# A change to a kernel

A Trainium2 kernel in raw Bass. Each change is traced through the code before it is run; then its result is given, and at the end why.

## The inputs

From the reference program:

~~~python
D_MODEL = 1024
BATCH = 1
SEQ = 512
DEPTH = 1
N_META = 16
N_HEADS = 8
HEAD_DIM = 128
ATTN_WIDTH = N_HEADS * HEAD_DIM
N_IDX_HEADS = 8
IDX_DIM = 64
TOPK_MAX = 256
CONV_WIDTH = D_MODEL
CONV_K = 3
D_FF = ((8 * D_MODEL // 3 + 255) // 256) * 256
Q_BLOCK = 128
EPS = 1e-6
IDX_SCALE = (N_IDX_HEADS ** -0.5) * (IDX_DIM ** -0.5)
_PROJ_SIZES = [ATTN_WIDTH, ATTN_WIDTH, ATTN_WIDTH,
               N_IDX_HEADS * IDX_DIM, IDX_DIM, N_IDX_HEADS,
               CONV_WIDTH, CONV_WIDTH, CONV_WIDTH,
               D_MODEL, D_MODEL]
PROJ_WIDTH = int(sum(_PROJ_SIZES))
PROJ_SPLITS = [int(s) for s in np.cumsum(_PROJ_SIZES)[:-1]]
CHUNK = 64
MIX = D_MODEL
W_LRU = MIX // 2
LRU_BLOCKS = 8
LRU_BW = W_LRU // LRU_BLOCKS
LRU_C = 8.0
CONV_A = 4
SB_HEADS = 4
SB_DH = MIX // 4 // SB_HEADS
SB_W = SB_HEADS * SB_DH
DF_HEADS = 4
DF_DV = MIX // 4 // DF_HEADS
DF_DQK = DF_DV // 2
DF_W = DF_HEADS * DF_DV
D_FF_2 = ((8 * D_MODEL // 3 + 255) // 256) * 256
CONV_FF = 3
def setup_inputs(seed=0):
    out = dict(first_inputs(seed))
    for name, value in second_inputs(seed + 1).items():
        if name != "x":
            out[name + "_2"] = value
    return out
def setup_inputs(seed=0):
    import zlib
    import numpy as np
    out = dict(_drawn_inputs(seed))
    spreads = {}
    factors = {'norm_ffn_g': 3.501,
     'norm1_g_2': 3.212,
     'conv_a_b_2': 8.476,
     'b_rgate_2': 35.903,
     'b_igate_2': 33.338,
     'lam_k1_2': 8.0,
     'subln_g_2': 28.665,
     'norm2_g_2': 11.413,
     'conv_ff_b_2': 23.593,
     'final_g_2': 22.953}
    for name, (base, spread) in spreads.items():
        noise = np.random.default_rng([zlib.crc32(name.encode()), seed]).standard_normal(out[name].shape)
        drawn = base * np.exp(spread * noise) if base else spread * noise
        out[name] = __import__('jax').numpy.asarray(drawn.astype(out[name].dtype))
    for name, factor in factors.items():
        out[name] = (out[name] * factor).astype(out[name].dtype)
    return out
~~~

## The kernel

This version passes the check below. Parts that the changes do not touch are left out, as marked.

~~~python
from contextlib import ExitStack
import numpy as np
import concourse.bass as bass
from concourse import mybir
F32 = mybir.dt.float32
F32R = mybir.dt.float32r
I32 = mybir.dt.int32
ALU = mybir.AluOpType
ACT = mybir.ActivationFunctionType
AX = mybir.AxisListType
P = 128
D = 1024
KC = D // P
T = 512
META = 16
N = T + META
HALF = N // 2
CONV_AT = META - 4
CONV_HALF = (N - CONV_AT) // 2
BANK = 512
QB = T // P
HEADS = 8
IDX_HEADS, IDX_DIM = 8, 64
# ... lines 24 to 29 left out
FF = 2816
FFC = FF // P
# ... lines 32 to 41 left out
C_Q, C_K, C_V, C_QI, C_KI, C_CU, C_CB, C_CC, C_GA, C_GB = 0, 1024, 2048, 3072, 3584, 3656, 4680, 5704, 6728, 7752
# ... lines 43 to 48 left out
FIRST, COUNT, OWNER, LETGO = {}, {}, {}, {}
# ... lines 50 to 52 left out
    FIRST[_name], COUNT[_name], OWNER[_name] = _p, _count, _owner
# ... lines 54 to 62 left out
SLOTS = 4
# ... lines 64 to 77 left out
V_MIX, V_CW, V_FFN, V_FIN, V_N1, V_CAW, V_CAB, V_BR, V_BI, V_LAM, V_N2, V_FIN2, V_ROWS = 0, 8, 32, 40, 48, 56, 72, 76, 80, 84, 88, 96, 104
def two_blocks(nc, x, meta_tokens, norm_mix_g, w_in, w_attn_out, conv_w, w_conv_out, w_out, norm_ffn_g, w_gate,
# ... lines 80 to 82 left out
    with ExitStack() as ctx:
        def sem(name):
            return ctx.enter_context(nc.semaphore(name))
        top = [(nc.sbuf_base + 255) // 256 * 256]
        def region(nbytes):
            at = top[0]
            top[0] += (nbytes + 63) // 64 * 64
            return [at, top[0]]
        def place(reg, name, shape, dt=F32):
            nbytes = int(np.prod(shape[1:])) * 4
            t = nc.alloc_sbuf_tensor_at(name, shape, dt, offset=reg[0])
            reg[0] += (nbytes + 31) // 32 * 32
            assert reg[0] <= reg[1], (name, reg)
            return t
        def again(reg, start):
            return [start, reg[1]]
        def solo(name, shape, dt=F32):
# ... lines 100 to 102 left out
        RAW = place(r_weights, "RAW", [P, SLOTS, KC, P])
        WH = place(r_weights, "WH", [P, SLOTS, KC, P], F32R)
        WL = place(again(r_weights, w0), "WL", [P, SLOTS, KC, P], F32R)
        ident = solo("ident", [P, P])
        ones = solo("ones", [P, P])
# ... lines 108 to 111 left out
        VEC = solo("VEC", [P, 3, P])
        eps_t = solo("eps_t", [P, 1])
        zero_t = solo("zero_t", [P, 1])
# ... lines 115 to 119 left out
        RS = solo("RS", [P, 2])
        RINV = solo("RINV", [P, 4])
        small = solo("small", [P, 128])
# ... lines 123 to 128 left out
        XH = place(r_a, "XH", [P, KC, N], F32R)
        XL = place(r_a, "XL", [P, KC, N], F32R)
# ... lines 131 to 141 left out
        V = place(r_b, "V", [P, 5, D])
        rb2 = again(r_b, b0)
        XR = place(rb2, "XR", [P, QB, D])
        XM = place(rb2, "XM", [META, D])
        VR = place(rb2, "VR", [P, 3, P])
        rb3 = again(r_b, b0)
        BH = place(rb3, "BH", [P, KC, T], F32R)
        BL = place(rb3, "BL", [P, KC, T], F32R)
        PT2_AT = b0 + 2 * 4 * KC * T
        PT2 = place(again(r_b, PT2_AT), "PT2", [P, 2, T])
        rb4 = again(r_b, b0)
        OUT = place(rb4, "OUT", [P, QB, D])
# ... lines 154 to 166 stand in the diff
        SQK = place(rx3, "SQK", [P, 4, T])
        DQK = place(rx3, "DQK", [P, 4, T])
# ... lines 169 to 174 stand in the diff
        g0 = r_g[0]
        GA = place(r_g, "GA", [P, KC, T])
        rg2 = again(r_g, g0)
        QI = place(rg2, "QI", [P, 4, T])
        KI = place(rg2, "KI", [P, N])
        WIT = place(rg2, "WIT", [P, N])
        rg3 = again(r_g, g0)
        V2 = place(rg3, "V2", [P, QB, 512])
        GY = place(rg3, "GY", [P, 4, T])
        HG = place(again(r_g, g0), "HG", [P, KC, T])
        r_s = region(4 * QB * (PADS + N))
        s0 = r_s[0]
        S = place(r_s, "S", [P, QB, PADS + N])
        rs2 = again(r_s, s0)
        rs3 = again(r_s, s0)
        RF = place(rs3, "RF", [P, T])
        BIAS = place(rs3, "BIAS", [P, 2, T])
        rs2 = again(r_s, s0 + 4 * T)
        WR = place(rs2, "WR", [P, 2, 4, P])
# ... lines 194 to 204 stand in the diff
        rt3 = again(r_t, t0)
        LT = place(rt3, "LT", [P, 2, N])
        CT = place(rt3, "CT", [P, 2, T])
        PT = place(rt3, "PT", [P, 2, 5 * P])
        QS = place(rt3, "QS", [P, 2, P])
        YS = place(rt3, "YS", [P, 2, P])
        rt4 = again(r_t, t0)
# ... lines 212 to 214 left out
        rt9 = again(r_t, t0)
# ... lines 216 to 229 left out
        PS = ctx.enter_context(nc.psum_tensor("PS", [P, 8, BANK], F32))
        PJ = PS[:, 0:4, :].rearrange("p (s h) n -> p s h n", s=2)
        PX, PB = PS[:, 4:6, :], PS[:, 6:8, :]
        PB6, PB7 = PS[:, 6, :], PS[:, 7, :]
# ... lines 234 to 240 left out
        DF_S = PS[:, 4:8, :]
        DF_T = [PS[:, 2, :], PS[:, 3, :]]
        OC_TURN = [PS[:, 5, :], PS[:, 6, :]]
        WO2_BANKS = [PS[:, b, :] for b in (3, 6, 4, 7)]
        SCALED = [PX[:, 0, :], PX[:, 1, :], PB6, PB7]
        PX_flat = PX[:, :, :].rearrange("p a n -> p (a n)")
        h_scratch = nc.dram_tensor("h_scratch", (P, KC, T), F32).ap()
        raw_loaded = [sem(f"raw_loaded{i}") for i in range(SLOTS)]
        w_hi = sem("w_hi")
        w_ready = sem("w_ready")
        pool_seen = sem("pool_seen")
        dve_seen, act_seen = sem("dve_seen"), sem("act_seen")
        panel_done = sem("panel_done")
        freed = {"act": sem("freed_act"), "dve": sem("freed_dve")}
# ... lines 255 to 269 stand in the diff
        fin_ms = sem("fin_ms")
        gate_scaled, silu_ready, taps_done = sem("gate_scaled"), sem("silu_ready"), sem("taps_done")
        a_hi, a_lo = sem("a_hi"), sem("a_lo")
        b_hi, b_lo = sem("b_hi"), sem("b_lo")
        h_stored, h_loaded = sem("h_stored"), sem("h_loaded")
        ki_ready, ki_twin = sem("ki_ready"), sem("ki_twin")
# ... lines 276 to 305 left out
        block = ctx.enter_context(nc.Block())
        def pick(t, i):
            return t[:, bass.ds(i, 1)].rearrange("p o n -> p (o n)")
        def bank_of(name, i):
            p = FIRST[name] + i
# ... lines 311 to 316 stand in the diff
            return U[:, bass.ds(c, 1), CONV_AT:N].rearrange("p o (a n) -> p (o a) n", a=2)
        A_USE, B_USE = {}, {}
        for _use, _pieces in ((A_USE, [("mix", KC), ("conv", KC), ("mixed", KC), ("act0", 8), ("act1", 8), ("act2", 6), ("m2", 7),
                                       ("ff0", 8), ("ff1", 8), ("ff2", 6)]),
                              (B_USE, [("y", KC), ("ffn", KC), ("n1", KC), ("n2", KC)])):
            _b = 0
            for _n_, _c in _pieces:
                _use[_n_] = _b
                _b += _c
        M2 = {piece: A_USE["m2"] + i + 1 for i, piece in enumerate(["lru", "df0", "df1", "sb0", "sb1", "sb2", "sb3"])}
# ... lines 327 to 340 stand in the diff
                rows(at, 0, v.rearrange("(c p) -> c p", p=P), KC)
            rows(V_CW, 0, conv_w.rearrange("o j (c p) -> (o j c) p", p=P), 3 * KC)
            rows(V_CAW, 0, conv_a_w.rearrange("o j (c p) -> (o j c) p", p=P), 4 * 4)
            taps = conv_ff_w.rearrange("o j (c p) -> (o j c) p", p=P)
            rows(0, 1, taps[0:4 * FFC], 4 * FFC)
            rows(0, 2, taps[4 * FFC:6 * FFC], 2 * FFC)
            rows(2 * FFC, 2, flat(conv_ff_b), 2 * FFC)
            for h in range(2):
# ... lines 349 to 361 stand in the diff
                        load((first + j) % SLOTS, src(i, j), first - SLOTS + 1 + j + i * SLOTS)
            def columns(w, c0, width=P):
                return lambda i, j: w[:, bass.ds(i * (4 * width) + (c0 + j * width), width)]
            def pairs(wa, ca, wb, cb):
                return lambda i, j: (wa if j % 2 == 0 else wb)[:, bass.ds(i * (2 * P) + ((ca if j % 2 == 0 else cb) + j // 2 * P), P)]
            def gate_up(name, wa, ca, wb, cb, g):
                c0, n = GROUPS[g]
                run(FIRST[name], n // 2, pairs(wa, ca + c0 * P, wb, cb + c0 * P))
# ... lines 370 to 378 stand in the diff
            with sp.Fori(0, 2) as i:
                for j in range(12):
                    c0 = (C_CB, C_GA, C_GB)[j % 3]
                    load((FIRST["gates"] + j) % SLOTS, w1[:, bass.ds(i * (4 * P) + (c0 + j // 3 * P), P)],
                         FIRST["gates"] + j - SLOTS + 1 + i * 12)
            for name, w in (("co", w_conv_out), ("ao", w_attn_out), ("wo", w_out)):
                run(FIRST[name], 2, columns(w[0], 0))
                if name == "co":
                    sp.wait_ge(h_stored, 16)
                    sp.wait_ge(a_lo, A_USE["conv"] + KC)
                    sp.dma_start(H[:], h_scratch).then_inc(h_loaded, 16)
# ... lines 390 to 402 left out
            for j in range(COUNT["wo2a"]):
                p = FIRST["wo2a"] + j
                load(p % SLOTS, w_out_2[0][0:512, j * P:(j + 1) * P], p - SLOTS + 1)
                sp.dma_start(RAW[:, p % SLOTS, 4:M2_KC], w_out_2[0][768:D, j * P:(j + 1) * P].rearrange("(k p) c -> p k c", p=P)).then_inc(
# ... lines 407 to 413 left out
            for b in range(QB):
                sp.wait_ge((out_ready, out_ready_dve)[b % 2], b // 2 + 1)
                sp.dma_start(out[0, b * P:(b + 1) * P, :], OUT[:, b]).then_inc(stored, 16)
            sp.wait_ge(stored, 16 * QB)
        @block.gpsimd
        def _(pool):
            pool.memset(ident[:], 0.0).then_inc(const_step, 1)
            pool.memset(ones[:], 1.0).then_inc(const_step, 1)
            pool.memset(hide[:], 0.0).then_inc(const_step, 1)
            pool.memset(eps_t[:], EPS).then_inc(const_step, 1)
            pool.memset(zero_t[:], 0.0).then_inc(const_step, 1)
            pool.memset(eps2_t[:], EPS * EPS).then_inc(const_step, 1)
            pool.memset(unseen[:], 0.0).then_inc(const_step, 1)
            pool.memset(nones[:], -1.0).then_inc(const_step, 1)
            pool.wait_ge(const_step, 8)
# ... lines 429 to 438 left out
            def split(slot, loaded, p, kc):
                pool.wait_ge(raw_loaded[slot], loaded)
                pool.sem_inc(pool_seen, 1)
                nc.gpsimd.tensor_scalar(WH[:, slot, 0:kc], RAW[:, slot, 0:kc], 1.0, 1.0, ALU.mult, ALU.mult).then_inc(w_hi, 1)
                pool.wait_ge(w_hi, p + 1)
                nc.gpsimd.tensor_tensor(WL[:, slot, 0:kc], RAW[:, slot, 0:kc], WH[:, slot, 0:kc].bitcast(F32), ALU.subtract).then_inc(w_ready, 1)
            def splits(first, last, kc=KC, twice=0):
                turns = (last - first) // SLOTS
                with pool.Fori(0, turns) as i:
                    for j in range(SLOTS):
                        p = first + j
# ... lines 450 to 456 stand in the diff
                p = FIRST["wo2a"] + j
                split(p % SLOTS, 16 * (p // SLOTS + 1 + j // SLOTS + 1), p, M2_KC)
            splits(FIRST["wo2b"], FIRST["gv0"] + 2, twice=2)
            pool.sem_inc(ss_added["n2"], 1)
            pool.memset(SS[:], 0.0).then_inc(ss_added["n2"], 1)
            for c in range(KC):
                pool.wait_ge(sq_ready["n2"], c + 1)
                pool.wait_ge(ss_added["n2"], c + 2)
                nc.gpsimd.tensor_tensor(SS[:], SS[:], T1[:, c % 4], ALU.add).then_inc(ss_added["n2"], 1)
            splits(FIRST["gv0"] + 2, FIRST["ed2"], twice=2)
            splits(FIRST["ed2"], PANELS, GROUPS[2][1], twice=2)
        @block.tensor
        def _(pe):
            mm = nc.tensor.matmul
# ... lines 471 to 474 left out
            def panel(name, i, at, rhs, ready, wide=0, rows=P, kc=KC, ks=None, owner=None, fresh=False):
                s, w_at = slot_of(name, i), weights_of(name, i)
                rh, rl = rhs
                ks = range(kc) if ks is None else ks
                if ks[0] == 0:
                    pe.wait_ge(w_ready, at + (FIRST[name] + 1))
                    who = owner or OWNER[name]
                    if owner is None:
                        back = 3 if name in FOUR_DEEP and not fresh else 1
                        pe.wait_ge(freed[who], at + (LETGO[name][who] - back))
                parts = [(WH, rh), (WL, rh), (WH, rl)]
                last = None
                for k in ks:
                    for n, (w, a) in enumerate(parts):
                        if ready is not None and n == 0 and k == kc - 1:
                            pe.wait_ge(a_hi if ready[0] is a_lo else b_hi, ready[1] + k + 1)
                        elif ready is not None and (n == 0 or n == 2 and k == kc - 1):
                            pe.wait_ge(ready[0], ready[1] + k + 1)
                        st, sp_ = k == 0 and n == 0, k == kc - 1 and n == 2
                        if wide:
                            for h in range(2):
                                last = mm(PJ[0:rows, s, h, 0:wide], w[:, w_at, k, 0:rows], a[:, k, h * wide:(h + 1) * wide], start=st, stop=sp_)
                        else:
                            last = mm(bank_of(name, i)[0:rows], w[:, w_at, k, 0:rows], a[:, k, :], start=st, stop=sp_)
                if ks[-1] == kc - 1:
                    last.then_inc(panel_done, 1)
# ... lines 501 to 507 left out
            def stage(name, rhs, ready, late=0, sums=None, then=None, together=False, kc=KC, **kw):
# ... lines 509 to 533 left out
                turns = (COUNT[name] - first) // SLOTS
                if turns == 1:
                    for j in range(SLOTS):
                        panel(name, first + j, first + j, rhs, ready, kc=kc, fresh=fresh and first == 0 and j < 2, **kw)
                elif turns:
                    assert not fresh or first
                    with pe.Fori(0, turns) as i:
                        for j in range(SLOTS):
                            panel(name, j, i * SLOTS + (first + j), rhs, ready, kc=kc, **kw)
            def late_sum(name):
                pe.wait_ge(ss_added[name], KC + 2)
                mm(PX[:, 0, 0:T], ones[:], SS[:], start=True, stop=True).then_inc(ss_summed[name], 1)
            a_wide = (XH[:, :, :], XL[:, :, :])
            a_x = (XH[:, :, META:N], XL[:, :, META:N])
# ... lines 548 to 573 stand in the diff
                last = nc.tensor.transpose(PB6[:, b * 8:b * 8 + 8], WIT[64:72, META + b * P:META + (b + 1) * P], ident[64:72, 64:72])
            last.then_inc(wq_done, 1)
            def index_product(n):
                b, h = n // IDX_HEADS, n % IDX_HEADS
                r = 64 * (h % 2)
                if n >= 2:
# ... lines 580 to 582 left out
                last = mm(dst[:, 0:min(EXT[b], BANK)], lhs, KI[r:r + 64, 0:min(EXT[b], BANK)], start=True, stop=True)
                if EXT[b] > BANK:
                    last = mm(dst[:, BANK:EXT[b]], lhs, KI[r:r + 64, BANK:EXT[b]], start=True, stop=True)
# ... lines 586 to 597 left out
            pe.wait_ge(relu_done, QB * IDX_HEADS)
            def v_panel(par, c):
                panel("v", par, c, a_wide, mix, wide=HALF)
            def v_turn(par, c):
# ... lines 602 to 605 left out
                nc.tensor.transpose(PX[0:META, 1, 0:P], VTT[:, par, T:N], ident[:]).then_inc(v_turned, 1)
# ... lines 607 to 626 left out
            def turn_p(i, r, u):
# ... lines 628 to 632 left out
                nc.tensor.transpose(TAIL_P[0:META, 0:P], LT[:, u % 2, (b + 1) * P:EXT[b]], ident[:]).then_inc(p_turned, 1)
            def pv(i, r, u):
                j, b = units[u]
                at = bass.ds(i * (4 * P) + (2 * r + j) * P, P)
# ... lines 637 to 642 left out
            def turn_y(i, r, u):
                pe.wait_ge(ys_ready, i * (2 * NU) + (r * NU + u + 2))
                pe.wait_ge(y_ready, i * (2 * NU) + (r * NU + u + 1))
                nc.tensor.transpose(TURNED_Y[:, 0:P], YS[:, u % 2], ident[:]).then_inc(y_turned, 1)
# ... lines 647 to 672 left out
            n1 = (b_lo, B_USE["n1"])
            def between_sums():
                pe.wait_ge(ss_added["n1"], KC + 2)
                mm(PX[:, 0, 0:T], ones[:], SS[:], start=True, stop=True)
                mm(PX[:, 1, 0:T], ones[:], SSB[:], start=True, stop=True).then_inc(ss_summed["n1"], 1)
            stage("xa", b_t, n1, late=1, then=between_sums)
            pe.wait_ge(small_loaded, 16 * (6 + 4))
            pe.wait_ge(rt_ready["n1"], 2)
            for c in range(COUNT["dqk"]):
# ... lines 682 to 685 left out
                for g in range(2):
                    mm(RGATE[g], WR[:, g, c, :], XC[:, c, :], start=True, stop=True).then_inc(rg_done, 1)
# ... lines 688 to 789 left out
            def last_rows(j, b, k):
# ... lines 791 to 795 left out
                if k == 1:
                    last.then_inc(panel_done if b == 3 else wo2_out, 1)
# ... lines 798 to 801 left out
            pe.wait_ge(a_lo, M2["lru"])
# ... lines 803 to 816 left out
            for j in range(COUNT["wo2b"]):
                pe.wait_ge(w_ready, FIRST["wo2b"] + j + 1)
                if j == 0:
                    for b in range(4):
                        last_rows(0, b, 0)
                    pe.wait_ge(a_lo, M2["sb3"])
# ... lines 823 to 834 left out
            pe.wait_ge(ss_added["fin2"], KC + 2)
            for b in range(QB):
                last = mm(PB6[:, b:b + 1], SS[:, b * P:(b + 1) * P], ones[:, 0:1], start=b == 0, stop=True, skip_group_check=True)
            last.then_inc(ss_summed["fin2"], 1)
            pe.wait_ge(hg_ready, KC)
            for b in range(QB):
                if b == 3:
                    pe.wait_ge(out_ready, 1)
                for k in range(KC):
                    last = nc.tensor.transpose(OUT_BANKS[b][:, k // 4, k % 4 * P:(k % 4 + 1) * P], HG[:, k, b * P:(b + 1) * P], ident[:])
                last.then_inc(out_turned, 1)
        @block.scalar
        def _(act):
# ... lines 848 to 875 stand in the diff
                act.wait_ge(panel_done, at + (FIRST[name] + 1))
            after("ki", 0)
            go(cols(KI[0:64, :], N), PJ[0:64, 0, :, 0:HALF], ACT.Copy).then_inc(ki_ready, 1)
            go(cols(WIT[64:72, :], N), PJ[64:72, 0, :, 0:HALF], ACT.Copy).then_inc(freed["act"], 1)
            act.wait_ge(ki_ready, 1)
            act.dma_start(KI[64:128, :], KI[0:64, :]).then_inc(ki_twin, 16)
            def copies(name, dst, wide=False):
                with act.Fori(0, COUNT[name] // 2) as i:
                    for j in range(2):
                        s = slot_of(name, j)
                        after(name, i * 2 + j)
                        if wide:
                            go(cols(dst(i * 2 + j), N), PJ[:, s, :, 0:HALF], ACT.Copy).then_inc(freed["act"], 1)
                        else:
                            go(dst(i * 2 + j), PJ[:, s, 0, :], ACT.Copy).then_inc(freed["act"], 1)
            copies("qi", lambda c: pick(QI, c))
            per_half = QB * IDX_HEADS // (2 * COUNT["q"])
            for h in range(2 * COUNT["q"]):
# ... lines 894 to 899 left out
                if h % 2 == 1:
                    after("q", h // 2)
                    go(QT[:, h // 2], PJ[:, slot_of("q", h // 2), 0, :], ACT.Copy).then_inc(freed["act"], 1)
            copies("k", lambda c: pick(KT, c), wide=True)
            def v_copy(par, c):
                after("v", c)
                go(cols(VTT[:, par, :], N), PJ[:, slot_of("v", par), :, 0:HALF], ACT.Copy).then_inc(freed["act"], 1)
            def v_values(c):
                act.wait_ge(v_turned, c + 1)
                at = bass.ds(c * P, P)
                go(V[:, 0:4, at], PX[:, 0, :].rearrange("p (t d) -> p t d", t=4), ACT.Copy)
                go(V[0:META, 4, at], PX[0:META, 1, 0:P], ACT.Copy).then_inc(v_ready, 1)
# ... lines 912 to 922 left out
            go(small[:, 4:8], small[:, 0:4], ACT.Exp, scale=-1.0).then_inc(cl_exp, 1)
            act.wait_ge(lam_sum, 1)
            go(small[:, 42:44], small[:, 40:42], ACT.Exp).then_inc(lam_e, 1)
            with act.Fori(0, COUNT["cu"] // 2) as i:
                for j in range(2):
                    after("cu", i * 2 + j)
                    go(conv_cols(i * 2 + j), PJ[:, slot_of("cu", j), :, 0:CONV_HALF], ACT.Copy).then_inc(freed["act"], 1)
            units = [(j, b) for j in range(2) for b in range(QB)]
            NU = len(units)
            act.wait_ge(h_stored, 16)
            act.wait_ge(p_padded, 1)
            with act.Fori(0, 4) as i:
                def stage_q(u):
# ... lines 936 to 939 left out
                    go(QS[:, u % 2], QT[:, bass.ds(i * 2 + j, 1), b * P:(b + 1) * P].rearrange("p o n -> p (o n)"),
                       ACT.Copy, scale=ATT_SCALE).then_inc(qs_ready, 1)
                stage_q(0)
                stage_q(1)
                for s in range(NU + 4):
                    j = s // 2
                    if s % 2 == 1 and j < 6 and j % 3 != 0:
                        act.wait_ge(panel_done, i * 6 + (FIRST["gates"] + j + 1))
                        go(pick(GA if j % 3 == 1 else GB, i * 2 + j // 3), PJ[:, slot_of("gates", j), 0, :],
                           ACT.Tanh, scale=0.5).then_inc(freed["act"], 1)
                    if 0 <= s - 3 < NU:
                        u = s - 3
                        act.wait_ge(y_turned, i * NU + (u + 1))
                        act.sem_inc(act_seen, 1)
                        go(QT[:, bass.ds(i * 2 + units[u][0], 1), units[u][1] * P:(units[u][1] + 1) * P].rearrange("p o n -> p (o n)"),
                           TURNED_Y[:, 0:P], ACT.Copy).then_inc(y_ready, 1)
                    if 0 <= s - 1 < NU:
# ... lines 957 to 960 left out
                        go(PT[0:META, u % 2, 4 * P:5 * P], TAIL_P[0:META, 0:P], ACT.Copy).then_inc(pt_ready, 1)
                    if s < NU:
                        b = units[s][1]
                        act.wait_ge(max_ready, i * NU + (s + 1))
                        go(LT[:, s % 2, 0:EXT[b]], LT[:, s % 2, 0:EXT[b]], ACT.Exp, bias=NMX[:, s % 2:s % 2 + 1],
                           accum_out=RS[:, s % 2:s % 2 + 1]).then_inc(exp_done, 1)
                    if s + 2 < NU:
                        stage_q(s + 2)
            act.wait_ge(panel_done, FIRST["co"])
            act.wait_ge(freed["dve"], LETGO["co"]["dve"])
            for k in range(KC):
                go(AH[:, k], U[:, k, META:N], ACT.Copy).then_inc(a_hi, 1)
            act.wait_ge(y_ready, 1 + HEADS * QB)
            for k in range(KC):
                go(BH[:, k], QT[:, k], ACT.Copy).then_inc(b_hi, 1)
# ... lines 976 to 980 left out
            with act.Fori(0, 4) as i:
                for j in range(2):
                    act.wait_ge(mixed_ready, i * 2 + (j + 1))
                    go(pick(AH, i * 2 + j), pick(GB, i * 2 + j), ACT.Copy).then_inc(a_hi, 1)
# ... lines 985 to 1030 left out
            def df_exp_of(u):
                E = (DF_UNITS[u][1] + 1) * P
                act.wait_ge(df_max, u + 1)
                for m in range(2):
                    at = 2 * (u % 4) + m
# ... lines 1036 to 1047 left out
            for c in range(4):
                act.wait_ge(freed["dve"], LETGO["xa"]["dve"] + c + 1)
                go(XC[:, c], XA[:, c, 3:T + 3], ACT.Identity, bias=VEC[:, 0, V_CAB + c:V_CAB + c + 1],
                   scale=VEC[:, 0, V_CAW + 12 + c:V_CAW + 13 + c]).then_inc(xc_base, 1)
            def decays(c):
# ... lines 1053 to 1063 left out
                go(A2[:, c % 2], RP[:, c], ACT.Square).then_inc(lru_a, 1)
            def gelu_square(h):
                act.wait_ge(freed["dve"], LETGO["ya"]["dve"] + 2 * h + 2)
                go(GY[:, 2 * h:2 * h + 2], YA[:, 2 * h:2 * h + 2], ACT.Square, scale=GELU_ROOT).then_inc(gelu_sq, 1)
# ... lines 1068 to 1070 left out
            go(TH[:], TH[:], ACT.Sqrt, scale=0.25).then_inc(lru_root, 1)
            def sb_decline(n):
# ... lines 1073 to 1078 left out
                go(x, x, ACT.Exp, scale=-1.0).then_inc(act_step, 1)
            def sb_log(n):
                x = SBX[:, n % 2]
                act.wait_ge(act_step, 2 * n + 2)
                go(x, x, ACT.Ln, bias=ones[:, 0:1]).then_inc(sb_ln, 1)
# ... lines 1084 to 1086 left out
            def sb_hi(n):
                r, c = 64 * (n % 2), n // 2
                act.wait_ge(sb_pv, n + 1)
                go(AH[r:r + 64, 6 + c], SB_SET[n % 2][r:r + 64, 0:T], ACT.Copy).then_inc(a_hi, 1)
# ... lines 1091 to 1094 left out
            for d in range(1, DF_PAIRS + 1):
# ... lines 1096 to 1108 left out
                if d in (5, 7):
                    h = d // 2 - 2
                    act.wait_ge(gelu_in, h + 1)
                    go(GY[:, 2 * h:2 * h + 2], GY[:, 2 * h:2 * h + 2], ACT.Tanh, scale=GELU_C).then_inc(gelu_t, 1)
            act.wait_ge(oc_sq, len(DF_UNITS))
            go(small[:, 80:96], small[:, 64:80], ACT.Sqrt, bias=eps_t[:], scale=1.0 / 64).then_inc(oc_root, 1)
            act.wait_ge(outa_ready, 1)
            go(AH[:, 0:4], XC[:], ACT.Copy).then_inc(a_hi, 1)
            for c in range(2):
                act.wait_ge(oc_turned, c + 1)
                go(AH[:, 4 + c], OC_TURN[c], ACT.Identity, bias=zero_t[:], scale=GSUB[:]).then_inc(a_hi, 1)
# ... lines 1120 to 1128 left out
            for o in range(KC):
# ... lines 1130 to 1133 left out
                go(BH[:, o], H[:, o], ACT.Identity, bias=zero_t[:], scale=VEC[:, 0, V_N2 + o:V_N2 + o + 1]).then_inc(b_hi, 1)
                act.wait_ge(ss_added["n2"], max(o - 1, 1))
                go(T1[:, o % 4], H[:, o], ACT.Square).then_inc(sq_ready["n2"], 1)
            root("n2")
            for g, (c0, n) in enumerate(GROUPS):
                name = f"gv{g}"
                with act.Fori(0, n // 2) as i:
                    for j in range(2):
                        q = i * 2 + j
                        for m in range(2):
                            act.wait_ge(freed["dve"], i * 4 + (LETGO[name]["dve"] + 2 * j + m + 1))
                            act.sem_inc(act_seen, 1)
                            go(T1[:, 2 * j + m], SCALED[2 * j + m], ACT.Identity,
                               bias=VEC[:, 2, bass.ds(q + (2 * FFC + FFC * m + c0), 1)],
                               scale=VEC[:, 2, bass.ds(q + (FFC * m + c0), 1)]).then_inc(conv_base, 1)
                            if m == 0:
                                act.wait_ge(taps_done, i * 4 + (2 * c0 + 2 * j + 1))
                                go(SG[:, j], T1[:, 2 * j], ACT.Tanh, scale=0.5).then_inc(tanh_ready, 1)
                        act.wait_ge(ff_step, q + (FFC + c0 + 1))
                        act.sem_inc(act_seen, 1)
                        go(pick(AH, q), T2[:, j], ACT.Copy).then_inc(a_hi, 1)
            feed("fin2", "ed2", None, None, None)
            act.wait_ge(ss_summed["fin2"], 1)
            go(small[:, 112:116], PB6[:, 0:QB], ACT.Sqrt, bias=eps_t[:], scale=1.0 / D).then_inc(rt_ready["fin2"], 1)
            act.wait_ge(rstd_ready["fin2"], 1)
            for b in (0, 2):
                act.wait_ge(out_turned, b + 1)
                go(OUT[:, b], OUT_BANKS[b].rearrange("p a n -> p (a n)"), ACT.Identity, bias=zero_t[:],
                   scale=small[:, 116 + b:117 + b]).then_inc(out_ready, 1)
        @block.vector
        def _(dve):
            ts, tt, stt = nc.vector.tensor_scalar, nc.vector.tensor_tensor, nc.vector.scalar_tensor_tensor
            for e, credit in ((freed["dve"], CREDIT), (logits_ready, 1), (ys_ready, 1)):
                dve.sem_inc(e, credit)
            steps = [0]
            def step(ins):
                ins.then_inc(dve_step, 1)
                steps[0] += 1
            def settled():
                dve.wait_ge(dve_step, steps[0])
            dve.wait_ge(consts_ready, 5)
# ... lines 1175 to 1200 stand in the diff
                dve.wait_ge(panel_done, at + (FIRST[name] + 1))
            dve.wait_ge(wq_done, 1)
            ts(WQ[:].rearrange("p b h -> p (b h)"), PB6[:, 0:QB * IDX_HEADS], IDX_SCALE, None, ALU.mult).then_inc(wq_ready, 1)
            dve.wait_ge(wq_ready, 1)
            for b in range(QB):
                sc = S[:, b, PADS:PADS + EXT[b]]
                for h in range(IDX_HEADS):
                    n = b * IDX_HEADS + h
                    dve.wait_ge(relu_done, n + 1)
                    if h == 0:
                        ts(sc, RL[:, n % 2, 0:EXT[b]], WQ[:, b, h:h + 1], None, ALU.mult).then_inc(score_step, 1)
                    else:
                        dve.wait_ge(score_step, n)
                        stt(out=sc, in0=RL[:, n % 2, 0:EXT[b]], scalar=WQ[:, b, h:h + 1], in1=sc,
                            op0=ALU.mult, op1=ALU.add).then_inc(score_step, 1)
            dve.wait_ge(score_step, QB * IDX_HEADS)
            for b in range(QB):
                own = S[:, b, PADS + EXT[b] - P:PADS + EXT[b]]
                tt(own, own, hide[:], ALU.add).then_inc(topk_step, 1)
                nc.vector.memset(S[:, b, 0:PADS], SENTINEL).then_inc(topk_step, 1)
            for b in range(QB):
                base = 2 * QB + b * 2 * ROUNDS
                row = S[:, b, 0:PADS + EXT[b]]
                with dve.Fori(0, ROUNDS) as i:
                    dve.wait_ge(topk_step, i * 2 + base)
                    dve.sem_inc(dve_seen, 1)
                    nc.vector.max(MX8[:], row).then_inc(topk_step, 1)
                    dve.wait_ge(topk_step, i * 2 + (base + 1))
                    dve.sem_inc(dve_seen, 1)
                    nc.vector.match_replace(row, MX8[:], row, TAKEN).then_inc(topk_step, 1)
            dve.wait_ge(topk_step, 2 * QB * (1 + ROUNDS // 1))
            for b in range(QB):
                m = S[:, b, PADS:PADS + EXT[b]]
                ts(m, m, TAKEN / 1.5, HIDDEN, ALU.is_gt, ALU.mult).then_inc(mask_ready, 1)
            dve.wait_ge(mask_ready, QB)
            for b in range(QB):
                own = S[:, b, PADS + EXT[b] - P:PADS + EXT[b]]
                tt(own, own, hide[:], ALU.min).then_inc(mask_ready, 1)
            dve.wait_ge(vec_ready, 1)
            step(tt(GF1[:], VEC[:, 0, V_FIN:V_FIN + KC], VEC[:, 0, V_N1:V_N1 + KC], ALU.mult))
            lam = VEC[:, 0, V_LAM:V_LAM + 4]
            stt(out=small[:, 0:4], in0=lam, scalar=-1.0, in1=lam, op0=ALU.mult, op1=ALU.max).then_inc(cl_ready, 1)
# ... lines 1243 to 1246 left out
            nc.vector.tensor_reduce(small[:, 40:42], LAMV[:, 0:4:2, :], AX.X, ALU.add).then_inc(lam_sum, 1)
# ... lines 1248 to 1279 left out
            with dve.Fori(0, 4) as i:
                for j in range(2):
                    after("cc", i * 2 + j)
                    u = conv_cols(i * 2 + j)
                    tt(u, u, PJ[:, slot_of("cc", j), :, 0:CONV_HALF], ALU.mult).then_inc(freed["dve"], 1)
# ... lines 1285 to 1288 left out
            with dve.Fori(0, 4) as i:
                def conv(j):
# ... lines 1291 to 1296 left out
                    ts(CT[:, j], seen(2), tap(2), None, ALU.mult).then_inc(conv_step, 1)
                    for t in (1, 0):
                        dve.wait_ge(conv_step, i * 6 + (3 * j + 2 - t))
                        stt(out=CT[:, j], in0=seen(t), scalar=tap(t), in1=CT[:, j], op0=ALU.mult, op1=ALU.add).then_inc(conv_step, 1)
                for s in range(NU + 2):
                    if s in (1, 7):
# ... lines 1303 to 1305 left out
                        tt(U[:, bass.ds(i * 2 + j, 1), META:N].rearrange("p o n -> p (o n)"), CT[:, j],
                           PJ[:, slot_of("gates", 3 * j), 0, :], ALU.mult).then_inc(freed["dve"], 1)
                    if 0 <= s - 1 < NU:
                        u = s - 1
                        dve.wait_ge(exp_done, i * NU + (u + 1))
                        nc.vector.reciprocal(RINV[:, u % 4:u % 4 + 1], RS[:, u % 2:u % 2 + 1]).then_inc(rinv_ready, 1)
# ... lines 1312 to 1402 left out
            dve.sem_inc(ss_added["n1"], 1)
# ... lines 1404 to 1434 left out
            def df_logits(u):
                n, b = DF_UNITS[u]
                E = (b + 1) * P
                at, h = 48 + 2 * (u % 4), u % 2
# ... lines 1439 to 1444 left out
            def df_combine(v):
                E = (DF_UNITS[v][1] + 1) * P
                at = 2 * (v % 4)
# ... lines 1448 to 1657 left out
~~~

## The check

Each version is built for the chip and then run in the instruction-level simulator with its race detector on. The run must end, and the outputs must be finite and agree with the reference within bounds. A version can fail by a data race, a semaphore race, a deadlock, NaN or inf, wrong values, a read of memory that it has not written, or a refusal by the build. The simulator fills memory that was never written with NaN and refuses most reads of bytes that still belong to an earlier tile.

## Change 1, to the kernel above

~~~diff
--- before.py
+++ after.py
@@ -154,13 +154,14 @@
         r_q = region(4 * KC * T + 64)
         q0 = r_q[0]
         QT = place(r_q, "QT", [P, HEADS, T])
+        XSM = place(again(r_q, q0), "XSM", [META, D])
         rq2 = again(r_q, q0)
         XA = place(rq2, "XA", [P, 4, T + 3])
         YA = place(rq2, "YA", [P, 4, T])
         L = [place(again(r_q, q0), "L0", [P, 2, 2, T]), place(again(r_a, a0 + 4 * 8 * T), "L1", [P, 2, 2, T])]
         r_x = region(4 * KC * N)
         x0 = r_x[0]
-        H0 = place(r_x, "H0", [P, KC, N])
+        H0 = place(r_x, "H0", [P, KC, T])
         rx2 = again(r_x, x0)
         GB = place(rx2, "GB", [P, KC, T])
         rx3 = again(r_x, x0)
@@ -169,6 +170,7 @@
         r_u = region(4 * KC * N)
         u0 = r_u[0]
         U = place(r_u, "U", [P, KC, N])
+        XS = place(again(r_u, u0), "XS", [P, QB, D])
         ru2 = again(r_u, u0)
         H = place(ru2, "H", [P, KC, T])
         r_g = region(4 * KC * T)
@@ -194,11 +196,8 @@
         R = place(rs2, "R", [P, T])
         r_t = region(4 * (4 * T + QB * 256 + 2 * T + 4 * T))
         t0 = r_t[0]
-        SQ = place(r_t, "SQ", [P, 2, N])
-        TN = place(r_t, "TN", [P, 2, N])
-        RT = place(r_t, "RT", [P, N])
-        RSTD = place(r_t, "RSTD", [P, N])
-        SSM = place(r_t, "SSM", [P, N])
+        SQX = place(r_t, "SQX", [P, 2, QB, T])
+        SQM = place(r_t, "SQM", [META, D])
         rt2 = again(r_t, t0)
         RL = place(rt2, "RL", [P, 2, N])
         VTT = place(rt2, "VTT", [P, 2, N])
@@ -255,15 +254,18 @@
         consts_ready = sem("consts_ready")
         const_step = sem("const_step")
         x_loaded = [sem(f"x_loaded{h}") for h in range(2)]
-        meta_loaded, vec_loaded, mix_summed = sem("meta_loaded"), sem("vec_loaded"), sem("mix_summed")
-        xt_done, h0_ready = sem("xt_done"), sem("h0_ready")
+        meta_loaded, vec_loaded, gain_loaded = sem("meta_loaded"), sem("vec_loaded"), sem("gain_loaded")
+        gain_turned, gain_ready = sem("gain_turned"), sem("gain_ready")
+        xt_done, h0_act, h0_dve = sem("xt_done"), sem("h0_act"), sem("h0_dve")
+        sums_cleared, sq_act, sq_dve = sem("sums_cleared"), sem("sq_act"), sem("sq_dve")
+        sq_total, root_ready, rstd_mix = sem("sq_total"), sem("root_ready"), sem("rstd_mix")
+        xs_ready = [sem(f"xs_ready{h}") for h in range(2)]
+        xn_done = sem("xn_done")
         vec_done, vec_ready = sem("vec_done"), sem("vec_ready")
-        NORMS = ["mix", "ffn", "n1", "n2", "fin2"]
+        NORMS = ["ffn", "n1", "n2", "fin2"]
         sq_ready = {n: sem(f"sq_ready_{n}") for n in NORMS}
-        ms_added = {n: sem(f"ms_added_{n}") for n in NORMS}
         rt_ready = {n: sem(f"rt_ready_{n}") for n in NORMS}
         rstd_ready = {n: sem(f"rstd_ready_{n}") for n in NORMS}
-        normed = {n: sem(f"normed_{n}") for n in NORMS}
         LATE = ["ffn", "n1", "n2", "fin2"]
         ss_added = {n: sem(f"ss_added_{n}") for n in LATE}
         ss_summed = {n: sem(f"ss_summed_{n}") for n in LATE}
@@ -311,6 +313,9 @@
             if name in TWO_DEEP:
                 return PJ[:, 0, p % 2, :]
             return PJ[:, p % 2, p % 4 // 2 if name in FOUR_DEEP else 0, :]
+        def turned(k):
+            at = (2 + 2 * (k % 3)) * BANK + BANK - META
+            return PS[:, :, :].rearrange("p b n -> p (b n)")[:, at:at + N]
         def cols(ap, w):
             return ap.rearrange("p (a n) -> p a n", a=2) if w == N else ap
         def conv_cols(c):
@@ -327,14 +332,24 @@
         @block.sync
         def _(sp):
             sp.dma_start(XM[:], meta_tokens).then_inc(meta_loaded, 16)
+            sp.dma_start(VR[V_MIX:V_MIX + KC, 0, :], norm_mix_g.rearrange("o (c p) -> (o c) p", p=P)).then_inc(gain_loaded, 16)
             for h in range(2):
                 half_d = slice(h * (D // 2), (h + 1) * (D // 2))
                 sp.dma_start(XR[:, :, half_d], x[0].rearrange("(t p) d -> p t d", p=P)[:, :, half_d]).then_inc(x_loaded[h], 16)
+            w1, w2 = w_in[0], w_in_2[0]
+            def load(slot, src, free):
+                if free is not None:
+                    sp.wait_ge(panel_done, free)
+                k, b = src.shape[0] // P, src.shape[1] // P
+                sp.dma_start(RAW[:, slot, 0:k * b].rearrange("p (k b) c -> p k (b c)", b=b),
+                             src.rearrange("(k p) c -> p k c", p=P)).then_inc(raw_loaded[slot], 16)
+            load(0, w1[:, C_KI:C_KI + P], None)
+            load(1, w1[:, C_QI:C_QI + P], None)
             def rows(at, tile, src, n):
                 sp.dma_start(VR[at:at + n, tile, :], src).then_inc(vec_loaded, 16)
             def flat(v):
                 return v.rearrange("o (c p) -> (o c) p", p=P)
-            for at, v in ((V_MIX, norm_mix_g), (V_FFN, norm_ffn_g), (V_N1, norm1_g), (V_CAB, conv_a_b), (V_BR, b_rgate),
+            for at, v in ((V_FFN, norm_ffn_g), (V_N1, norm1_g), (V_CAB, conv_a_b), (V_BR, b_rgate),
                           (V_BI, b_igate), (V_LAM, lru_lambda), (V_N2, norm2_g)):
                 rows(at, 0, flat(v), v.shape[1] // P)
             for at, v in ((V_FIN, norm_final_g), (V_FIN2, final_g)):
@@ -349,13 +364,6 @@
                 sp.dma_start(GSUB[64 * h:64 * h + 64, :], subln_g.rearrange("o d -> d o")).then_inc(small_loaded, 16)
             for n, v in enumerate((lam_q1, lam_k1, lam_q2, lam_k2)):
                 sp.dma_start(LAMV[:, n, :], v[0].partition_broadcast(P)).then_inc(small_loaded, 16)
-            sp.wait_ge(x_loaded[0], 16)
-            def load(slot, src, free):
-                if free is not None:
-                    sp.wait_ge(panel_done, free)
-                k, b = src.shape[0] // P, src.shape[1] // P
-                sp.dma_start(RAW[:, slot, 0:k * b].rearrange("p (k b) c -> p k (b c)", b=b),
-                             src.rearrange("(k p) c -> p k c", p=P)).then_inc(raw_loaded[slot], 16)
             def run(first, blocks, src):
                 with sp.Fori(0, blocks) as i:
                     for j in range(SLOTS):
@@ -370,9 +378,7 @@
             def down(name, w, g):
                 c0, n = GROUPS[g]
                 run(FIRST[name], 2, columns(w[c0 * P:(c0 + n) * P], 0))
-            w1, w2 = w_in[0], w_in_2[0]
-            load(0, w1[:, C_KI:C_KI + P], None)
-            for p in range(1, 5):
+            for p in range(2, 5):
                 load(p % SLOTS, w1[:, C_QI + (p - 1) * P:C_QI + p * P], p - SLOTS + 1 if p >= SLOTS else None)
             for name, c0 in (("q", C_Q), ("k", C_K), ("v", C_V), ("cu", C_CU), ("cc", C_CC)):
                 run(FIRST[name], 2, columns(w1, c0))
@@ -450,7 +456,14 @@
                         split(p % SLOTS, i * 16 + 16 * (p // SLOTS + 1 + twice), i * SLOTS + p, kc)
                 for p in range(first + turns * SLOTS, last):
                     split(p % SLOTS, 16 * (p // SLOTS + 1 + twice), p, kc)
-            splits(0, FIRST["dn2"])
+            split(0, 16, 0, KC)
+            pool.wait_ge(rstd_mix, 1)
+            for h in range(2):
+                half_d = slice(h * (D // 2), (h + 1) * (D // 2))
+                nc.gpsimd.tensor_scalar(XSM[:, half_d], XM[:, half_d], small[0:META, 88:89], None, ALU.mult).then_inc(xs_ready[h], 1)
+            for p in range(1, SLOTS):
+                split(p, 16, p, KC)
+            splits(SLOTS, FIRST["dn2"])
             splits(FIRST["dn2"], FIRST["xa"], GROUPS[2][1])
             splits(FIRST["xa"], FIRST["wo2a"])
             for j in range(COUNT["wo2a"]):
@@ -548,26 +561,40 @@
             a_conv = (XH[:, :, CONV_AT:N], XL[:, :, CONV_AT:N])
             a_t = (AH[:, :, :], AL[:, :, :])
             b_t = (BH[:, :, :], BL[:, :, :])
+            mix = (a_lo, A_USE["mix"])
             pe.wait_ge(consts_ready, 5)
-            pe.wait_ge(meta_loaded, 16)
+            pe.wait_ge(gain_loaded, 16)
+            nc.tensor.transpose(PB7[:, 0:KC], VR[V_MIX:V_MIX + KC, 0, :], ident[0:KC, 0:KC]).then_inc(gain_turned, 1)
             for k in range(KC):
                 if k % (KC // 2) == 0:
                     pe.wait_ge(x_loaded[k // (KC // 2)], 16)
-                if k >= 2:
-                    pe.wait_ge(h0_ready, k - 1)
+                if k == KC - 1:
+                    pe.wait_ge(gain_ready, 1)
                 for t in range(QB):
-                    nc.tensor.transpose(PJ[:, k % 2, 0, t * P:(t + 1) * P], XR[:, t, k * P:(k + 1) * P], ident[:])
-                nc.tensor.transpose(PJ[:, k % 2, 1, 0:META], XM[:, k * P:(k + 1) * P], ident[0:META, 0:META]).then_inc(xt_done, 1)
-            pe.wait_ge(vec_loaded, 16 * 15)
+                    last = nc.tensor.transpose(PS[:, k, t * P:(t + 1) * P], XR[:, t, k * P:(k + 1) * P], ident[:])
+                last.then_inc(xt_done, 1)
+            def turn_scaled(k):
+                if k % (KC // 2) == 0:
+                    pe.wait_ge(xs_ready[k // (KC // 2)], 5)
+                if k < 3:
+                    pe.wait_ge(h0_act, (2, 3, 4)[k])
+                    pe.wait_ge(h0_dve, (2, 3, 4)[k])
+                at = 2 + 2 * (k % 3)
+                nc.tensor.transpose(PS[:, at, BANK - META:BANK], XSM[:, k * P:(k + 1) * P], ident[0:META, 0:META])
+                for t in range(QB):
+                    last = nc.tensor.transpose(PS[:, at + 1, t * P:(t + 1) * P], XS[:, t, k * P:(k + 1) * P], ident[:])
+                last.then_inc(xn_done, 1)
+            for k in range(3):
+                turn_scaled(k)
+            for k in range(KC):
+                panel("ki", 0, 0, a_wide, mix, wide=HALF, rows=IDX_DIM + IDX_HEADS, ks=[k])
+                if k + 3 < KC:
+                    pe.wait_ge(a_lo, A_USE["mix"] + k + 1)
+                    turn_scaled(k + 3)
+            pe.wait_ge(vec_loaded, 16 * 14)
             for t, rows in enumerate((V_ROWS, 88, 88)):
                 last = nc.tensor.transpose(PB6[:, t * P:t * P + rows], VR[0:rows, t, :], ident[0:rows, 0:rows])
             last.then_inc(vec_done, 1)
-            pe.wait_ge(ms_added["mix"], KC)
-            for h in range(2):
-                last = mm(PX[:, h, 0:HALF], ones[:], SSM[:, h * HALF:(h + 1) * HALF], start=True, stop=True)
-            last.then_inc(mix_summed, 1)
-            mix = (a_lo, A_USE["mix"])
-            panel("ki", 0, 0, a_wide, mix, wide=HALF, rows=IDX_DIM + IDX_HEADS)
             stage("qi", a_x, mix)
             pe.wait_ge(freed["act"], LETGO["qi"]["act"])
             for b in range(QB):
@@ -848,28 +875,43 @@
             go = nc.scalar.activation
             for e, credit in ((freed["act"], CREDIT), (v_ready, 1), (pt_ready, 1), (y_ready, 1)):
                 act.sem_inc(e, credit)
-            def square(k):
-                act.wait_ge(h0_ready, k + 1)
-                if k >= 2:
-                    act.wait_ge(ms_added["mix"], k - 1)
-                go(SQ[:, k % 2], H0[:, k], ACT.Square).then_inc(sq_ready["mix"], 1)
+            act.wait_ge(const_step, 8)
+            go(small[:, 127:128], eps_t[:], ACT.Sqrt)
+            act.wait_ge(gain_turned, 1)
+            go(VEC[:, 0, V_MIX:V_MIX + KC], PB7[:, 0:KC], ACT.Copy).then_inc(gain_ready, 1)
+            act.wait_ge(meta_loaded, 16)
+            act.wait_ge(sums_cleared, 1)
+            go(SQM[:], XM[:], ACT.Square, accum_out=small[0:META, 68:69]).then_inc(sq_act, 1)
+            def residual_rows(k):
+                act.wait_ge(xt_done, k + 1)
+                go(H0[:, k], PS[:, k, :], ACT.Copy).then_inc(h0_act, 1)
+            for h in range(2):
+                act.wait_ge(x_loaded[h], 16)
+                for t in range(2):
+                    go(SQX[:, h, t], XR[:, t, h * T:(h + 1) * T], ACT.Square, accum_out=small[:, 64 + 5 * h + t:65 + 5 * h + t]).then_inc(sq_act, 1)
+                if h == 0:
+                    residual_rows(0)
+                    residual_rows(2)
+            act.wait_ge(sq_total, 1)
+            go(small[:, 79:84], small[:, 74:79], ACT.Sqrt, bias=eps_t[:], scale=1.0 / D).then_inc(root_ready, 1)
+            residual_rows(4)
+            act.wait_ge(rstd_mix, 1)
+            for h in range(2):
+                for t in range(2, QB):
+                    go(XS[:, t, h * T:(h + 1) * T], XR[:, t, h * T:(h + 1) * T], ACT.Copy, scale=small[:, 84 + t:85 + t]).then_inc(xs_ready[h], 1)
+            residual_rows(6)
+            act.wait_ge(gain_ready, 1)
             for k in range(KC):
-                act.wait_ge(xt_done, k + 1)
-                go(H0[:, k, META:N], PJ[:, k % 2, 0, :], ACT.Copy)
-                go(H0[:, k, 0:META], PJ[:, k % 2, 1, 0:META], ACT.Copy).then_inc(h0_ready, 1)
-                if k >= 1:
-                    square(k - 1)
-            square(KC - 1)
-            act.dma_start(h_scratch, H0[:, :, META:N]).then_inc(h_stored, 16)
+                act.wait_ge(xn_done, k + 1)
+                go(XH[:, k], turned(k), ACT.Identity, bias=zero_t[:], scale=VEC[:, 0, V_MIX + k:V_MIX + k + 1]).then_inc(a_hi, 1)
+            act.wait_ge(h0_dve, 4)
+            act.wait_ge(h0_act, 4)
+            act.dma_start(h_scratch, H0[:]).then_inc(h_stored, 16)
             act.wait_ge(vec_done, 1)
-            for t, n in enumerate((V_ROWS, 4 * FFC, 4 * FFC)):
-                last = go(VEC[:, t, 0:n], PB6[:, t * P:t * P + n], ACT.Copy)
+            go(VEC[:, 0, KC:V_ROWS], PB6[:, KC:V_ROWS], ACT.Copy)
+            for t in (1, 2):
+                last = go(VEC[:, t, 0:4 * FFC], PB6[:, t * P:t * P + 4 * FFC], ACT.Copy)
             last.then_inc(vec_ready, 1)
-            act.wait_ge(mix_summed, 1)
-            go(cols(RT[:], N), PX[:, :, 0:HALF], ACT.Sqrt, bias=eps_t[:], scale=1.0 / D).then_inc(rt_ready["mix"], 1)
-            for k in range(KC):
-                act.wait_ge(normed["mix"], k + 1)
-                go(XH[:, k], TN[:, k % 2], ACT.Copy).then_inc(a_hi, 1)
             def slot_of(name, i):
                 return (FIRST[name] + i) % 2
             def after(name, at):
@@ -1175,26 +1217,37 @@
             step(nc.vector.tensor_copy(DIST[:], DISTI[:]))
             settled()
             step(stt(out=DIST[:], in0=DIST[:], scalar=-1.0, in1=DIST[:], op0=ALU.mult, op1=ALU.max))
+            step(nc.vector.memset(small[:, 64:74], 0.0))
+            settled()
+            dve.sem_inc(sums_cleared, 1)
+            def residual_rows(k):
+                dve.wait_ge(xt_done, k + 1)
+                nc.vector.tensor_copy(H0[:, k], PS[:, k, :]).then_inc(h0_dve, 1)
+            for h in range(2):
+                dve.wait_ge(x_loaded[h], 16)
+                for t in range(2, QB):
+                    x_t = XR[:, t, h * T:(h + 1) * T]
+                    stt(out=SQX[:, h, t], in0=x_t, scalar=1.0, in1=x_t, op0=ALU.mult, op1=ALU.mult,
+                        accum_out=small[:, 64 + 5 * h + t:65 + 5 * h + t]).then_inc(sq_dve, 1)
+                if h == 0:
+                    residual_rows(1)
+                    residual_rows(3)
+            dve.wait_ge(sq_act, 5)
+            dve.wait_ge(sq_dve, 4)
+            tt(small[:, 74:79], small[:, 64:69], small[:, 69:74], ALU.add).then_inc(sq_total, 1)
+            residual_rows(5)
+            dve.wait_ge(root_ready, 1)
+            nc.vector.reciprocal(small[:, 84:89], small[:, 79:84]).then_inc(rstd_mix, 1)
+            dve.wait_ge(rstd_mix, 1)
+            for h in range(2):
+                for t in range(2):
+                    ts(XS[:, t, h * T:(h + 1) * T], XR[:, t, h * T:(h + 1) * T], small[:, 84 + t:85 + t], None, ALU.mult).then_inc(xs_ready[h], 1)
+            residual_rows(7)
+            dve.wait_ge(gain_ready, 1)
             for k in range(KC):
-                dve.wait_ge(sq_ready["mix"], k + 1)
-                if k == 0:
-                    nc.vector.tensor_copy(SSM[:], SQ[:, 0]).then_inc(ms_added["mix"], 1)
-                else:
-                    dve.wait_ge(ms_added["mix"], k)
-                    tt(SSM[:], SSM[:], SQ[:, k % 2], ALU.add).then_inc(ms_added["mix"], 1)
-            dve.wait_ge(vec_ready, 1)
-            dve.wait_ge(rt_ready["mix"], 1)
-            nc.vector.reciprocal(RSTD[:], RT[:]).then_inc(rstd_ready["mix"], 1)
-            dve.wait_ge(rstd_ready["mix"], 1)
-            for k in range(KC + 1):
-                if k < KC:
-                    if k >= 2:
-                        dve.wait_ge(a_lo, A_USE["mix"] + k - 1)
-                    stt(out=TN[:, k % 2], in0=H0[:, k], scalar=VEC[:, 0, V_MIX + k:V_MIX + k + 1], in1=RSTD[:],
-                        op0=ALU.mult, op1=ALU.mult).then_inc(normed["mix"], 1)
-                if k >= 1:
-                    dve.wait_ge(a_hi, A_USE["mix"] + k)
-                    tt(XL[:, k - 1], TN[:, (k - 1) % 2], XH[:, k - 1].bitcast(F32), ALU.subtract).then_inc(a_lo, 1)
+                dve.wait_ge(a_hi, A_USE["mix"] + k + 1)
+                stt(out=XL[:, k], in0=turned(k), scalar=VEC[:, 0, V_MIX + k:V_MIX + k + 1], in1=XH[:, k].bitcast(F32),
+                    op0=ALU.mult, op1=ALU.subtract).then_inc(a_lo, 1)
             def slot_of(name, i):
                 return (FIRST[name] + i) % 2
             def after(name, at):
~~~

### Trace

1. Hunks in order.
- Layout: XSM `[META, D]` at `q0`; H0 shrinks to `[P, KC, T]`; XS `[P, QB, D]` at `u0`; SQX and SQM replace SQ/TN/RT/RSTD/SSM at `t0`.
- Semaphores: h0_ready, mix_summed, the `"mix"` keys, ms_added and normed go; gain_*, h0_act/h0_dve, sq_*, xs_ready, xn_done and others come.
- `turned(k)`: a 528-column view across two PSUM banks.
- sync: gain row loaded apart, slots 0 and 1 loaded early, the x_loaded wait dropped.
- gpsimd: split(0), XSM scaling, splits 1 to 3, the rest.
- tensor: gain transpose to bank 7, x transposes to banks 0 to 7, scaled transposes interleaved with `ki`.
- scalar and vector: sums, residual copies, XS, XH, XL; VEC rows split in two.

2. Space. XSM needs 4096 bytes of r_q's 16448. XS needs 16384 of r_u's 16896. SQX is 2·4·512·4 = 16384 and SQM 4096, so 20480 of r_t's 4·6144 = 24576. H0 got smaller. All fit.

3. sync. vec_loaded count: seven in the first list, two FIN rows, conv_w, conv_a_w, and three tap/bias rows make 14, matching `pe.wait_ge(vec_loaded, 16 * 14)`. Row group V_MIX is covered by `pe.wait_ge(gain_loaded, 16)`, so VR[0:104] is whole at its transpose. load(1) takes `C_QI`, which is what p = 1 took before; `range(2, 5)` continues, and p = 4 waits for panel_done 1. `w1` is assigned before its first use.

4. gpsimd. split(0, 16, 0, KC) needs only raw_loaded[0], so w_ready reaches 1 before the rstd_mix wait. Slots 1 to 3 wait for 16. `splits(SLOTS, ...)` starts with p = 4: slot 0, raw_loaded 32, w_hi 5, as the old second turn did. XM is read with no direct meta_loaded wait. Is it ordered? scalar waits `meta_loaded, 16` before root_ready; vector waits root_ready before rstd_mix. Ordered. The read of small[0:META, 88:89] is behind rstd_mix itself. SBUF operands only.

5. Sums. vector clears small[:, 64:74], `settled()`, then sums_cleared. scalar writes columns 68, 64, 65, 69, 70; vector 66, 67, 71, 72; column 73 stays 0. sq_act reaches 1 + 4 = 5 and sq_dve 4, both waited in full. Column 74+t is 64+t plus 69+t; column 78 is the meta sum, 0 on partitions 16 to 127, whose root is sqrt(eps), finite. Roots go to 79:84, reciprocals to 84:89; consumers use 84+t and 88. Whether an accumulator adds or overwrites, the zero start gives the same result. The same-engine read of small[:, 84:89] has `dve.wait_ge(rstd_mix, 1)`, which the Trainium skill (VectorE, the DRAIN section) makes necessary.

6. First PSUM pass. The gain goes to PB7; scalar reads it and raises gain_ready; PE waits for that at k = 7 before writing bank 7. Trip k writes bank k alone. scalar copies banks 0, 2, 4, 6 and vector 1, 3, 5, 7, each behind xt_done k+1, so no bank is touched by two engines together. PSUM's page asks for separation by bank and quadrant; separate banks satisfy it.

7. Second pass. turn_scaled(0) writes banks 2, 3: h0_act 2 means banks 0, 2 copied, h0_dve 2 means 1, 3. k = 1 writes 4, 5 behind 3, 3; k = 2 writes 6, 7 behind 4, 4. xs_ready[h] gets 1 from gpsimd, 2 from scalar and 2 from vector, total 5, exactly the wait, so no subset can meet it. The view for k = 0 starts at 2·512+496 = 1520 and runs 528 columns: 16 meta columns, then all 512 of bank 3. The transposes fill exactly these. k = 7 uses banks 4, 5.

8. Reuse in the ring. turn_scaled(3) follows `pe.wait_ge(a_lo, 1)`; vector's XL[0] read follows a_hi 1, so both readers are finished. turn_scaled(4) additionally waits xs_ready[1]. turn_scaled(7) follows a_lo 5. Meanwhile scalar reads k+1 and vector k, in different bank pairs. Closed.

9. Does splitting `ki` by ks break its group? slot 0 of PJ is banks 0 and 1, whose H0 copies are done. ks=[0] waits w_ready 1 and gives start; ks=[7] gives stop and panel_done. k = 0 to 6 wait a_lo k+1; k = 7 waits a_hi 8, then a_lo 8. Interleaved transposes lie in banks 2 to 7. The Trainium skill (PSUM) limits a start's clearing to its own 2 KiB bank, so the partial sums survive.

10. Could the engines form a cycle? PE's x transposes need DMAs and gain_ready. scalar needs sums_cleared, xt_done 1, 3, then sq_total. vector gives sq_total after xt_done 2, 4 and both sums, then residual 5 (xt_done 6), then root_ready. scalar gives root_ready without xt_done 5 first. rstd_mix releases all XS pieces. residual 6 and 7 need xt_done 7, 8, already issued without XS. XH[k] needs xn_done k+1, which needs a_lo k−2 at most. No cycle.

11. VEC. Columns 0:8 come from PB7 behind gain_ready; 8:104 from PB6. The PB6 transposes follow PE's a_lo 8, so turned(2) and turned(5) in bank 6 are finished. vector's old vec_ready wait went away, but its next printed VEC read, GF1, has its own.

12. Operand legality. XL's stt has one PSUM input, turned(k), and one SBUF input. XH's Identity has pointer scale and bias, a form used elsewhere. XS uses `ACT.Copy` with a pointer scale, where the other printed pointer scales use Identity. The Trainium skill (ScalarE) allows scale as a pointer and names no exception for Copy beyond "operand handling"; this keeps some doubt. The DVE accum_out on stt is likewise new in the printed code. Its two SBUF inputs are the same slice, so same quadrant. `scale*in` in fp32 gives the same product in XH and XL.

13. Later tenants. QT and U are written after panel_done of q and cu, which follow PE's reads of XSM and XS. KT covers XR and the start of XM behind panel_done of k, V covers the rest of XM after v_turned, and all XR/XM readers reached PE through xs_ready. RL, written by scalar over SQX, follows sq_total, hence vector's SQX writes. GB waits h_stored; the H0 store waits h0_dve 4 and h0_act 4. The r_t tenants in lines 212 to 229 are left out. Any use of normed or ms_added in omitted lines is unseen; the late norms print ss_added instead.

14. Weighing. No fault follows from the printed lines. The riskiest new access is turned(k+3) over turned(k), closed by `pe.wait_ge(a_lo, A_USE["mix"] + k + 1)`. Remaining doubt lies in builder acceptance of the two operand forms of step 12. The forecast is a pass.

Verdict before the run: it passes the check (chance of passing: 83 in 100).

### Result

The version passed the check.

## Why change 1 passed

A near version failed with a data race:

~~~text
RaceCondition: Single-core race (core 0)
READ(eps_t_59) without proper synchronization with prior op WRITE(eps_t_59) which is Pool instruction #8, but this READ is only synchronized with Pool instructions through #4.
Prior Instruction I-1210 :  PL Memset out=[dt.float32@eps_t_59_set:[[1, 128], [1, 1]]] mode=Const constant=897988541  update:S[const_step]++1
Current Instruction I-9202 : ACT Activation out=[dt.float32@small_68_set+127:[[128, 128], [1, 1]]] in=[dt.float32@eps_t_59_set:[[1, 128], [1, 1]], 0, 1, 0] func=ActivationFunctionType.Sqrt 
~~~

From that version to this one:

~~~diff
--- before.py
+++ after.py
@@ -876,4 +876,5 @@
             for e, credit in ((freed["act"], CREDIT), (v_ready, 1), (pt_ready, 1), (y_ready, 1)):
                 act.sem_inc(e, credit)
+            act.wait_ge(const_step, 8)
             go(small[:, 127:128], eps_t[:], ACT.Sqrt)
             act.wait_ge(gain_turned, 1)
~~~

The weakest place is the new warm-up `go(small[:, 127:128], eps_t[:], ACT.Sqrt)`. It stands at the head of ScalarE's stream, before `act.wait_ge(gain_turned, 1)`, and reads a tile that Pool fills with `pool.memset(eps_t[:], EPS).then_inc(const_step, 1)`. In the unchanged kernel, ScalarE's first printed read of eps_t was the `"mix"` root behind `act.wait_ge(mix_summed, 1)`, and PE raised that only after its own `pe.wait_ge(consts_ready, 5)`.

Here `act.wait_ge(const_step, 8)` supplies the order. The eight printed memsets (ident, ones, hide, eps_t, zero_t, eps2_t, unseen, nones) each add 1, and Pool itself waits for 8 before going on, so the value 8 means that all eight are complete. The near version differs by that one line, and its message names exactly the pair: I-1210, the Pool memset of eps_t, against I-9202, the ScalarE Sqrt into `small_68_set+127`. ScalarE was synchronized with Pool only through #4, and the memset is #8.

The rule is that engines run unsynchronized and a cross-engine read needs a semaphore wait; the Trainium skill's overview states it and the message confirms it. The PSUM ring also holds, through `pe.wait_ge(a_lo, A_USE["mix"] + k + 1)`.

On a chip. No chip run of this version is shown, and a pass in the simulator leaves that open.

The trace in hindsight. Steps 6 to 10 carried the forecast: bank turns, semaphore counts and the absence of a cycle, all of which recount correctly. The trace never examined the warm-up Sqrt's read of eps_t or the wait before it, so it left the tested risk unclosed. Step 14 named another access as riskiest.

Step 11 is false in "its next printed VEC read, GF1": the XL `stt` reads `VEC[:, 0, V_MIX + k:V_MIX + k + 1]` first, behind `dve.wait_ge(gain_ready, 1)`.

Step 13 rests partly on left-out lines for RL's writer and the r_t tenants. The pass settles, for build and simulator, step 12's doubt over `ACT.Copy` with a pointer scale and `accum_out` on `stt`, and step 13's over names used in omitted lines.

To carry over. When a change adds an early instruction, such as a table warm-up, at the head of an engine's stream, check that this engine itself has waited for the memset of every constant the instruction reads, and count the increments up to the waited value.
